# A change to a kernel

A Trainium2 kernel in Tile. Each change is traced through the code before it is run; then its result is given, and at the end why.

## The inputs

From the reference program:

~~~python
D_MODEL = 1024
BATCH = 1
SEQ = 1024
DEPTH = 1
MIX_WIDTH = D_MODEL
DA_WIDTH = MIX_WIDTH // 2
ML_WIDTH = MIX_WIDTH - DA_WIDTH
DA_HEADS = 4
DA_VDIM = DA_WIDTH // DA_HEADS
DA_QKDIM = DA_VDIM // 2
DA_QK_COLS = DA_HEADS * 2 * DA_QKDIM
ML_HEADS = 4
ML_DIM = ML_WIDTH // ML_HEADS
ML_CHUNK = 64
ML_CONV = 4
FFN_CONV = 3
D_FF = 2816
Q_BLOCK = 128
NORM_EPS = 1e-6
IN_SIZES = (DA_QK_COLS, DA_QK_COLS, DA_WIDTH, 2 * ML_WIDTH, ML_WIDTH, ML_WIDTH, ML_HEADS, ML_HEADS)
IN_COLS = DA_QK_COLS * 2 + DA_WIDTH + 4 * ML_WIDTH + 2 * ML_HEADS
kernel_name = "hybrid_diffattn_mlstm_convglu"
_first_inputs = setup_inputs
_narrow_inputs = setup_inputs
~~~

The reference program's inputs, by name, type and shape:

~~~text
x: float32 [1, 1024, 1024]
attn_norm_w: float32 [1, 1024]
w_in: float32 [1, 1024, 3592]
mlstm_conv_w: float32 [1, 4, 1024]
mlstm_conv_b: float32 [1, 1024]
mlstm_igate_b: float32 [1, 4]
mlstm_fgate_b: float32 [1, 4]
lambda_q1: float32 [1, 64]
lambda_k1: float32 [1, 64]
lambda_q2: float32 [1, 64]
lambda_k2: float32 [1, 64]
diff_norm_w: float32 [1, 128]
mlstm_norm_w: float32 [1, 512]
w_out: float32 [1, 1024, 1024]
ffn_norm_w: float32 [1, 1024]
w_up: float32 [1, 1024, 5632]
ffn_conv_w: float32 [1, 3, 5632]
ffn_conv_b: float32 [1, 5632]
w_down: float32 [1, 2816, 1024]
final_norm_w: float32 [1024]
~~~

## The kernel

This version passes the check below. Parts that the changes do not touch are left out, as marked.

~~~python
import math
from contextlib import ExitStack
import numpy as np
import concourse.bass as bass
import concourse.tile as tile
from concourse import bass_utils, mybir
from concourse._compat import with_exitstack
F32 = mybir.dt.float32
F32R = mybir.dt.float32r
I32 = mybir.dt.int32
AF = mybir.ActivationFunctionType
ALU = mybir.AluOpType
PSUM = bass.MemoryType.PSUM
P = 128
S = 1024
D = 1024
NT = S // P
KC = D // P
H = 4
DFF = 2816
NJ = DFF // P
EPS = 1e-6
LAM_INIT = 0.8 - 0.6 * math.exp(-0.3 * 0)
CK = 128 ** -0.5
BIG = 1.0e34
SLOPE = [2.0 ** (-8.0 * (h + 1) / H) for h in range(H)]
LEAD = 5
DLEAD = 4
LAST = ([0, 1, 2], [3])
HELD = 4
YB = 3
RSC = -2.0 ** -13
@with_exitstack
def tile_hybrid(ctx: ExitStack, tc: tile.TileContext, I: dict, out: bass.AP):
    nc = tc.nc
    V = nc.vector
    A = nc.scalar
    PE = nc.tensor
    GP = nc.gpsimd
    cp = ctx.enter_context(tc.tile_pool(name="cp", bufs=1))
    sp = ctx.enter_context(tc.tile_pool(name="sp", bufs=2))
    dp = ctx.enter_context(tc.tile_pool(name="dp", bufs=1, space=bass.MemoryType.DRAM))
    class Scope:
        def __init__(self, name, **kw):
            self.st = ExitStack()
            self.pool = self.st.enter_context(tc.tile_pool(name=name, bufs=1, reuse_waits="tile", **kw))
        def t(self, shape, dt=F32, tag=None, bufs=1):
            return self.pool.tile(shape, dt, name=tag, tag=tag, bufs=bufs)
        def close(self):
            self.st.close()
    wp = Scope("wp")
    def sm8(n=8, name="s8"):
        return sp.tile([P, n], F32, name=name, tag=name)
    def rsqrt(v, n, k=""):
        y = sm8(n, "rs_a" + k)
        V.tensor_scalar(y.bitcast(I32), v.bitcast(I32), -0.5, 1597463007.0, op0=ALU.mult, op1=ALU.add)
        for i in range(3):
            u = sm8(n, "rs_u" + k)
            V.tensor_tensor(u, y, y, op=ALU.mult)
            V.scalar_tensor_tensor(u, u, -0.5, v, op0=ALU.mult, op1=ALU.mult)
            y2 = sm8(n, f"rs_{i}" + k)
            V.scalar_tensor_tensor(y2, u, 1.5, y, op0=ALU.add, op1=ALU.mult)
            y = y2
        return y
    def meps(ss, n, width, k=""):
        v = sm8(n, "mv" + k)
        V.tensor_scalar(v, ss, 1.0 / width, EPS, op0=ALU.mult, op1=ALU.add)
        return v
    cst = cp.tile([P, 4, P], F32, name="cst")
    ident, tri, mask, sel = (cst[:, i, :] for i in range(4))
    par = cp.tile([P, 56], F32, name="par")
# ... lines 72 to 74 left out
    gb = cp.tile([P, 8], F32, name="gb")
    lm = cp.tile([64, 4], F32, name="lm")
    ones = cp.tile([P, P], F32, name="ones")
    GP.memset(ones, 1.0)
    fcw = cp.tile([P, 2 * NJ, 4], F32, name="fcw")
    first = cp.tile([P, 1], F32, name="first")
    A.activation(first, ones[:, 0:1], AF.Tanh)
    V.tensor_scalar(wos[:, 0:4], wos[:, 0:4], 1.0 - LAM_INIT, None, op0=ALU.mult)
    mixed = dp.tile([NT, P, D], F32, name="mixed")
    x2d = dp.tile([NT, P, D], F32, name="x2d")
    actd = dp.tile([NJ, P, S], F32, name="actd")
    def split(dst, src, loeng, scale=None):
        if scale is None:
            A.activation(dst[:, 0, :], src, AF.Copy)
            loeng.tensor_tensor(dst[:, 1, :], src, dst[:, 0, :].bitcast(F32), op=ALU.subtract)
        else:
            A.activation(dst[:, 0, :], src, AF.Copy, scale=scale)
            V.scalar_tensor_tensor(dst[:, 1, :], src, scale, dst[:, 0, :].bitcast(F32), op0=ALU.mult, op1=ALU.subtract)
    def wtile():
        return wp.t([P, 2, 512], F32R, "w", 8)
    HV = (slice(0, 512), slice(512, 1024))
    def wpiece(src, scale, loeng, alloc=wtile):
        f = wp.t([P, 1024], F32, "wf", 2)
        nc.sync.dma_start(f, src)
        hl = []
        for t in HV:
            dst = alloc()
            hl.append(dst)
            split(dst, f[:, t], loeng, scale)
        return hl
# ... lines 105 to 111 left out
    def getw(ahead):
        n = used[0]
        used[0] += 1
        while len(made) < min(n + 1 + ahead, len(specs)):
            made.append(wpiece(*specs[len(made)]))
        return made[n]
    def ahead(n):
        while len(made) < min(used[0] + n, len(specs)):
            made.append(wpiece(*specs[len(made)]))
    def mm3(ps, sh, sl, mh, ml, first, last):
        PE.matmul(ps, sh, mh, start=first, stop=False)
        PE.matmul(ps, sh, ml, start=False, stop=False)
        PE.matmul(ps, sl, mh, start=False, stop=last)
    def mm3b(ps, sh, sl, w, first, last):
        PE.matmul(ps, sh, w[:, 0, :], start=first, stop=False)
        PE.matmul(ps, sl, w[:, 0, :], start=False, stop=False)
        PE.matmul(ps, sh, w[:, 1, :], start=False, stop=last)
    px = Scope("px")
    pr0 = Scope("pr0", side="right")
    pq = Scope("pq", side="right")
    pa = Scope("pa", side="right")
    psA = Scope("psA", space=PSUM)
    flip = [0]
    def small(shape):
        flip[0] ^= 1
        return psA.t(shape, tag="sa" if flip[0] else "sb")
    def big(shape):
        return psA.t(shape, tag="big", bufs=2)
    def mmps():
        return psA.t([P, 512], tag="mm", bufs=2)
    def rotate(n):
        return (mmps, lambda: big([P, 512]), lambda: small([P, 512]))[n % 3]()
    def banks(n):
        if n % 2 == 0:
            b = [big([P, S]) for _ in range(2)]
            return [b[k // 2][:, HV[k % 2]] for k in range(4)]
        return [mmps(), mmps(), small([P, 512]), small([P, 512])]
    XS = [P, 2, 512]
    WHERE = {"B11": (0, 0), "B12": (0, 1), "B21": (1, 0), "B22": (1, 1)}
    xb, raw = {}, {}
    def xbt():
        return px.t(XS, F32R, "xb", 16)
    def load_raw(n, i, tile_, cuts=False):
        a, hf = WHERE[n]
        k = 4 * a + 2 * i
        for c in ([slice(0, 1), slice(1, 2)] if cuts else [slice(0, 2)]):
            nc.sync.dma_start(tile_[:, c, :], I["xT"][:, k + c.start:k + c.stop, HV[hf]])
            if cuts and c.start == 0:
                first_weights()
    def split_x(n, i, f):
        hi, lo = xbt(), xbt()
        for c in range(2):
            k = 4 * WHERE[n][0] + 2 * i + c
            A.activation(hi[:, c, :], f[:, c, :], AF.Copy, scale=anw[:, k:k + 1])
            V.scalar_tensor_tensor(lo[:, c, :], f[:, c, :], anw[:, k:k + 1], hi[:, c, :].bitcast(F32), op0=ALU.mult, op1=ALU.subtract)
        xb.setdefault(n, []).append((hi, lo))
    def block(n, kc):
        return tuple(t[:, kc % 2, :] for t in xb[n][kc // 2])
    def xpart(kc, hf):
        return block(("B11", "B21", "B12", "B22")[kc // 4 + 2 * hf], kc % 4)
    ssx = cp.tile([P, NT], F32, name="ssx")
    wgf = pa.t([P, 512], tag="s", bufs=1)
    wg = wgf[:, 0:KC * 8].rearrange("p (c g) -> p c g", g=8)
    def square(tt):
        f = pa.t([P, S], tag="gs") if tt in (1, 3) else pr0.t([P, S], tag="B0")
        nc.sync.dma_start(f, I["x"][tt])
        A.activation(f, f, AF.Square, accum_out=ssx[:, tt:tt + 1])
    def scale_raw(n):
        for i in range(2):
            for c in range(2):
                k = 4 * WHERE[n][0] + 2 * i + c
                x_ = raw[n][i][:, c, :]
                V.tensor_scalar(x_, x_, anw[:, k:k + 1], None, op0=ALU.mult)
    wl, wt_, wn = [], {}, [0]
    WAHEAD = 6
    def wload(*srcs, spare=False):
        f = pa.t([P, 1024], tag="ta", bufs=4) if spare else wp.t([P, 1024], F32, "wf", 2)
        for s_, t in zip(srcs, HV if len(srcs) == 2 else (slice(0, 1024),)):
            nc.sync.dma_start(f[:, t], s_)
        return f
    def wprep(n):
        while wn[0] < min(n, len(wl)):
            wl[wn[0]](wn[0])
            wn[0] += 1
    def wtake(k, ahead=WAHEAD):
        wprep(k + 1 + ahead)
        return wt_.pop(k)
    def put(k, src, loeng):
        wt_[k] = wtile()
        split(wt_[k], src, loeng)
    shared = {}
    def half_pair(k, j, hf):
        if k == 0:
            nc.sync.dma_start(shared["f"][:, HV[1]], I["w_st"][2][:, HV[0]])
        elif k == 8:
            shared["f"] = shared["f8"]
        elif j % 2 == 0:
            shared["f"] = wload(*(I["w_st"][2 * jj][:, HV[hf]] for jj in (j, j + 1)))
        f = shared["f"][:, HV[j % 2]]
        if k < 2:
            wt_[k] = wtile()
# ... lines 213 to 216 left out
    def first_weights():
        f = shared["f"] = wp.t([P, 1024], F32, "wf", 2)
        nc.sync.dma_start(f[:, HV[0]], I["w_st"][0][:, HV[0]])
    def o_piece(k, i):
        if i % 2 == 0:
            shared["f"] = wload(I["w_mv"][2, i // 2])
        put(k, shared["f"][:, HV[i % 2]], V)
    for hf in range(2):
        wl += [lambda k, j=j, hf=hf: half_pair(k, j, hf) for j in range(4)]
        wl += [lambda k, i=i: o_piece(k, i) for i in range(4 * hf, 4 * hf + 4)]
    PORD = {0: (7, 4, 5, 6, 3)}
    GT, UP = {}, {}
    def pair_piece(k, j, p):
        h0, h1 = HV
# ... lines 231 to 247 left out
    OORD = (7, 4, 5, 6, 3)
    held = {}
    def hold(i):
        d = held[i] = pr0.t([P, 1024], tag="B0") if i else pa.t([P, 1024], tag="ta", bufs=4)
        nc.sync.dma_start(d, I["w_mv"][0, i])
        return d
# ... lines 254 to 274 left out
    def sum_raw(d, x_, y):
        for i in range(2):
            (V if i else GP).tensor_tensor(raw[d][i], raw[x_][i], raw[y][i], op=ALU.subtract)
    def split_sum(n, src, alloc=xbt, loeng=V):
        for f in raw[src]:
            hi, lo = alloc(), alloc()
            A.activation(hi, f, AF.Copy)
            loeng.tensor_tensor(lo, f, hi.bitcast(F32), op=ALU.subtract)
            xb.setdefault(n, []).append((hi, lo))
    RAWT = {"B11": (pq, "mqk", 8), "B12": (pq, "mqk", 8), "B21": (pa, "ta", 4), "B22": (pa, "ta", 4)}
    def get_raw(n, i):
        sc, tag, b = RAWT[n]
        f = sc.t(XS, tag=tag, bufs=b)
        raw.setdefault(n, []).append(f)
        load_raw(n, i, f, (n, i) == ("B11", 0))
        return f
    for i in range(2):
        f = get_raw("B11", i)
        if i == 0:
            wprep(1)
        split_x("B11", i, f)
        wprep(2 + 2 * i)
    scale_raw("B11")
    nc.sync.dma_start(cst, I["cst"])
    nc.sync.dma_start(wg, I["wg"])
    wprep(6)
    for n in ("B21", "B12", "B22"):
        if n == "B22":
            shared["f8"] = wload(*(I["w_st"][2 * jj][:, HV[1]] for jj in (0, 1)))
        for i in range(2):
            f = get_raw(n, i)
        scale_raw(n)
        if n != "B12":
            split_sum(n, n)
        if n == "B12":
            sum_raw("B11", "B12", "B11")
        wprep(8)
    sum_raw("B12", "B22", "B12")
    sum_raw("B22", "B22", "B11")
    sum_raw("B21", "B21", "B22")
    square(0)
    UP[0] = px.t(XS, tag="xb", bufs=16).rearrange("p c t -> p (c t)")
    nc.sync.dma_start(UP[0], I["w_st"][1])
    for tt in range(1, NT):
        square(tt)
    nc.sync.dma_start(gb, I["gb"].partition_broadcast(P))
    nc.sync.dma_start(lm, I["lm"])
    nc.sync.dma_start(fcw, I["fcw"])
    wg16 = pa.t([P, KC, 16], F32R, "wg16")
    V.tensor_copy(wg16[:, :, 0:8], wg)
    V.tensor_tensor(wg16[:, :, 8:16], wg, wg16[:, :, 0:8].bitcast(F32), op=ALU.subtract)
    rstd = cp.tile([P, NT], F32, name="rstd")
    rstdc = cp.tile([P, NT], F32, name="rstdc")
    rstdh = cp.tile([P, NT], F32, name="rstdh")
    RB = pr0.t([P, S], tag="RB")
    def stats():
        r = rsqrt(meps(ssx, NT, D), NT)
        V.tensor_copy(rstd, r)
        V.tensor_scalar(rstdc, r, CK, None, op0=ALU.mult)
        V.tensor_scalar(rstdh, r, 0.5, None, op0=ALU.mult)
        for hf in range(2):
            rbp = small([P, 512])
            for i in range(4):
                tt = hf * 4 + i
                PE.transpose(rbp[:, i * P:(i + 1) * P], rstd[:, tt:tt + 1].broadcast_to([P, P]), ident)
            A.activation(RB[:, hf * 512:(hf + 1) * 512], rbp, AF.Copy)
    def st_mm(ps, w, kc, hf):
        wt = w[kc // 4]
        k = slice(kc % 4 * P, (kc % 4 + 1) * P)
        mm3(ps, wt[:, 0, k], wt[:, 1, k], *xpart(kc, hf), kc == 0, kc == KC - 1)
    PROD = {1: "B11", 2: "B21", 3: "B22", 4: "T4", 5: "T1", 6: "T2", 7: "T3"}
    G = [pq.t([P, S], tag="mqk", bufs=8) for _ in range(4)]
    U = {}
    Tt = [pq.t([P, 2, 512], tag="Tt", bufs=4) for _ in range(4)]
    gs = pa.t([16, S], tag="gs")
    nprod = [0]
    def add(dst, src, ps):
        V.tensor_tensor(dst, src, ps, op=ALU.add)
    def qk_mm(ps, w, p, kc):
        k = slice(kc * P, (kc + 1) * P)
        mm3(ps, w[:, 0, k], w[:, 1, k], *block(PROD[p], kc), kc == 0, kc == 3)
    def tok(tiles, tt):
        return tiles[tt // 2][:, tt % 2, :]
    def od_mm(p, k, n):
        pss = banks(n)
        for kc in range(4):
            w = wtake(k + kc)
            sh, sl = block(PROD[p], kc)
            for tt in range(4):
                t = slice(tt * P, (tt + 1) * P)
                mm3b(pss[tt], sh[:, t], sl[:, t], w, kc == 0, kc == 3)
        return pss
    def gates_mm(*blocks):
        gp = small([16, 512])
        for n, (b, c0) in enumerate(blocks):
            for kc in range(4):
                for m, x_ in enumerate(block(b, kc)):
                    PE.matmul(gp, wg16[:, c0 + kc, :], x_, start=(n, kc, m) == (0, 0, 0), stop=(n, kc, m) == (len(blocks) - 1, 3, 1))
        return gp
    k = 0
    for p in (1, 2):
        for j in (0, 2):
            pss = [rotate(p + j // 2 + 1 if p == 1 else 4 - j // 2) for _ in range(2)]
            ws = [wtake(k + i, 4 if k == 0 else WAHEAD) for i in range(2)]
            for kc in range(4):
                for ps, w in zip(pss, ws):
                    qk_mm(ps, w, p, kc)
            for i in range(2):
                g0, g1 = (G[j + i][:, t] for t in HV)
                if p == 1:
                    A.activation(g1, pss[i], AF.Copy)
                else:
                    add(g0, g1, pss[i])
            k += 2
        pss = od_mm(p, k, p)
        k += 4
        for tt in range(4):
            if p == 1:
                A.activation(tok(Tt, 4 + tt), pss[tt], AF.Copy)
            else:
                add(tok(Tt, tt), tok(Tt, 4 + tt), pss[tt])
        if p == 1:
            split_sum("T4", "B21", loeng=GP)
            split_sum("T3", "B12", lambda: pr0.t(XS, F32R, "vda", 4))
        gp = gates_mm(("B11", 0) if p == 1 else ("B21", 4))
        if p == 1:
            V.tensor_copy(gs[:, HV[0]], gp)
            V.tensor_copy(gs[:, HV[1]], gp)
            split_sum("T1", "B11")
        else:
            add(gs[:, HV[0]], gs[:, HV[0]], gp)
            split_sum("T2", "B22")
    def conv_qk(ct, u):
        V.tensor_tensor(u, u, RB, op=ALU.mult)
        acc = pa.t([P, S], tag="ta", bufs=4)
        A.activation(acc, u, AF.Identity, bias=mcb[:, ct:ct + 1], scale=mcw[:, ct, 3:4])
        for d in (1, 2, 3):
            V.scalar_tensor_tensor(acc[:, d:], u[:, :S - d], mcw[:, ct, 3 - d:4 - d], acc[:, d:], op0=ALU.mult, op1=ALU.add)
        A.activation(u, acc, AF.Silu)
    def sums(p, first, g1, u0, u1, ps):
        if first == 7:
            todo = {4: [(u0, u1)], 5: [(u1, u1), (g1, g1)], 6: [(u0, u0), (u1, u1), (g1, g1)], 3: [(g1, g1)]}
        else:
            todo = {6: [(g1, g1)], 7: [(u0, g1)], 5: [(u1, u0), (g1, g1)], 4: [(u0, u0)], 3: [(g1, g1)]}
        if (first, p) == (7, 7):
            add(u1, g1, ps)
            return
        for dst, src in todo[p]:
            add(dst, src, ps)
    for j in range(4):
        order = PORD.get(j, (6, 7, 5, 4, 3))
        U[j] = pq.t([P, S], tag="mqk", bufs=8)
        for n, p in enumerate(order):
            ps = rotate(5 * j + n)
            w = wtake(k)
            k += 1
            for kc in range(4):
                qk_mm(ps, w, p, kc)
            sums(p, order[0], G[j][:, HV[1]], *(U[j][:, t] for t in HV), ps)
            if (j, p) == (0, 6):
                stats()
        if j == 0:
            gp = gates_mm(("T1", 0), ("B22", 4))
            add(gs[:, HV[1]], gs[:, HV[1]], gp)
        conv_qk(2 * j, G[j])
        conv_qk(2 * j + 1, U[j])
        if j == 0:
            for tt in range(4):
                A.activation(tok(Tt, tt), tok(Tt, tt), AF.Tanh, scale=rstdh[:, tt:tt + 1])
    mq, mk = [[(G if ct % 2 == 0 else U)[ct // 2] for ct in r] for r in (range(4), range(4, 8))]
    def reload(n, tags):
        for i, tag in enumerate(tags):
            f = (pr0 if tag == "B0" else pa).t(XS, tag=tag)
            load_raw(n, i, f)
            split_x(n, i, f)
    vda = []
    def vda_scale():
        for tt in (4, 5, 6, 7, 0, 1, 2, 3):
            A.activation(tok(vda, tt), tok(vda, tt), AF.Copy, scale=rstd[:, tt:tt + 1])
        ahead(1)
    def od_product(n):
        p = OORD[n]
        pss = od_mm(p, k + 4 * n, n)
        if p == 7:
            vda.extend(pr0.t([P, 2, 512], tag="vda", bufs=4) for _ in range(4))
        with tc.high_priority():
            for tt in (2, 3, 0, 1) if n % 2 else range(4):
                sums(p, 7, tok(Tt, 4 + tt), tok(vda, tt), tok(vda, 4 + tt), pss[tt])
    od_product(0)
    od_product(1)
    gtp = small([P, NT, 16])
    for tt in range(NT):
        PE.transpose(gtp[:, tt, :], gs[:, tt * P:(tt + 1) * P], ident[0:16, 0:16])
    gt = pa.t([P, 512], tag="s", bufs=1)[:, 0:NT * 16].rearrange("p (t g) -> p t g", g=16)
    V.tensor_copy(gt, gtp)
    ga = pa.t([P, NT, 8], tag="ga")
    V.tensor_tensor(ga, gt[:, :, 0:8], gt[:, :, 8:16], op=ALU.add)
    V.tensor_tensor(ga, ga, rstd.unsqueeze(2).broadcast_to([P, NT, 8]), op=ALU.mult)
    V.tensor_tensor(ga, ga, gb.unsqueeze(1).broadcast_to([P, NT, 8]), op=ALU.add)
    def c32(name, pool=cp):
        return cp.tile([P, NT * H], F32, name=name) if pool is cp else pa.t([P, NT * H], tag=name)
    def v3(a):
        return a.rearrange("p (t h) -> p t h", h=H)
    it, lf, tmp = c32("it", pa), c32("lf", pa), c32("gtmp", pa)
    V.tensor_copy(v3(it), ga[:, :, 0:4])
    zf = ga[:, :, 4:8]
    V.scalar_tensor_tensor(v3(tmp), zf, -1.0, zf, op0=ALU.mult, op1=ALU.max)
    A.activation(tmp, tmp, AF.Exp, scale=-1.0)
    A.activation(tmp, tmp, AF.Ln, bias=1.0)
    V.scalar_tensor_tensor(v3(lf), zf, 0.0, v3(tmp), op0=ALU.min, op1=ALU.subtract)
    xb["B11"], xb["B21"], xb["B12"] = [], [], []
    reload("B11", ("gs", "gs"))
    od_product(2)
    reload("B21", ("gs", "gs"))
    od_product(3)
    reload("B12", ("gs", "gs"))
    rows, rowi = (pa.t([H, S], tag="ta", bufs=4) for _ in range(2))
    for dst, src in ((rows, lf), (rowi, it)):
        for hf in range(2):
            rp = small([H, 512])
            for i in range(4):
                tt = hf * 4 + i
                PE.transpose(rp[:, i * P:(i + 1) * P], src[:, tt * H:(tt + 1) * H], ident)
            V.tensor_copy(dst[:, hf * 512:(hf + 1) * 512], rp)
    V.tensor_tensor_scan(rowi, rows, rowi, 0.0, op0=ALU.add, op1=ALU.max)
    vda_scale()
    od_product(4)
    mwd = dp.tile([2, NT, H * P], F32, name="mwd")
    def to_rows(k, src):
        tp = small([NT * H, P])
        PE.transpose(tp, src, ident)
        r = pa.t([P, 512], tag="s", bufs=1)[0:NT * H, 0:P]
        V.tensor_copy(r, tp)
        nc.sync.dma_start(mwd[k].rearrange("t (h l) -> (t h) l", h=H), r)
    mbp = small([P, 2, 32])
    for tt in range(NT):
        PE.transpose(mbp[:, 0, tt * H:(tt + 1) * H], rowi[:, tt * P:(tt + 1) * P], ident[0:H, 0:H])
    PE.matmul(mbp[:, 1, :], tri, lf, start=True, stop=True)
    mb = pa.t([P, 2, 32], tag="mb")
    V.tensor_copy(mb, mbp)
    mep = small([P, 2, 32])
    PE.matmul(mep, sel, mb, start=True, stop=True)
    me = pa.t([P, 2, 32], tag="me")
    V.tensor_copy(me, mep)
    Me = c32("Me", pa)
    Mt, gg, wprev, wst, wla, emt = (c32(n) for n in ("Mt", "gg", "wprev", "wst", "wla", "emt"))
    V.tensor_tensor(Mt, mb[:, 0, :], mb[:, 1, :], op=ALU.subtract)
    to_rows(0, Mt)
    V.tensor_tensor(gg, it, mb[:, 1, :], op=ALU.subtract)
    V.tensor_tensor(Me, me[:, 0, :], me[:, 1, :], op=ALU.subtract)
    V.tensor_tensor(wst, gg, Me, op=ALU.subtract)
    A.activation(wst, wst, AF.Exp)
    GP.memset(wprev[:, :H], 0.0)
    V.tensor_tensor(wprev[:, H:], me[:, 0, :28], Mt[:, H:], op=ALU.subtract)
    A.activation(wprev[:, H:], wprev[:, H:], AF.Exp)
    to_rows(1, wprev)
    V.tensor_tensor(wla[:, H:], me[:, 0, :28], Me[:, H:], op=ALU.subtract)
    A.activation(wla[:, H:], wla[:, H:], AF.Exp)
    A.activation(emt, mb[:, 0, :], AF.Exp, scale=-1.0)
    lpr = cp.tile([64, 2], F32, name="lpr")
    V.tensor_tensor(lpr, lm[:, 0:2], lm[:, 2:4], op=ALU.mult)
    lps = small([P, 2])
    PE.matmul(lps, ones[0:64, :], lpr, start=True, stop=True)
    le = cp.tile([P, 2], F32, name="le")
    A.activation(le, lps, AF.Exp)
    nlam = cp.tile([P, 1], F32, name="nlam")
    V.tensor_scalar(nlam, le[:, 1:2], le[:, 0:1], -LAM_INIT, op0=ALU.subtract, op1=ALU.add)
    for tt in range(4, 8):
        A.activation(tok(Tt, tt), tok(Tt, tt), AF.Tanh, scale=rstdh[:, tt:tt + 1])
    pa.close()
    pb = Scope("pb", side="right")
    def mv_proj(w, tts, banks=None):
        pss = [b() for b in banks] if banks else [mmps() for _ in tts]
        for kc in range(KC):
            wt = w[kc // 2][kc % 2]
            for ps, tt in zip(pss, tts):
                t = slice(tt % 4 * P, (tt % 4 + 1) * P)
                sh, sl = xpart(kc, tt // 4)
                mm3b(ps, sh[:, t], sl[:, t], wt, kc == 0, kc == KC - 1)
        return zip(pss, tts)
    ORDER = ([0, 1], [2], [3], [4], [5], [6], [7])
    Cst = pb.t([P, 2, H, 129], tag="Cst")
    vext = []
    def mlstm_chunk(tt):
        ts_ = slice(tt * P, (tt + 1) * P)
        cs = slice(tt * H, (tt + 1) * H)
        DT, nf = pb.t([P, H, P], tag="DT", bufs=2), pb.t([P, H, P], tag="nf", bufs=2)
        ve = vext[tt // 2]
        Co, Cn = Cst[:, (tt + 1) % 2], Cst[:, tt % 2]
        nc.sync.dma_start(DT.rearrange("p h l -> p (h l)"), mwd[0, tt].partition_broadcast(P))
        V.tensor_tensor(DT, DT, mask.unsqueeze(1).broadcast_to([P, H, P]), op=ALU.add)
        for h in range(H):
            A.activation(DT[:, h, :], DT[:, h, :], AF.Exp, bias=gg[:, tt * H + h:tt * H + h + 1], scale=-1.0)
        if tt > 0:
            qw = pb.t([P, H, P], tag="qw")
            nc.sync.dma_start(qw.rearrange("p h l -> p (h l)"), mwd[1, tt].partition_broadcast(P))
            for h in range(H):
                V.tensor_tensor(qw[:, h, :], qw[:, h, :], mq[h][:, ts_], op=ALU.mult)
        if tt < NT - 1:
            kw = pb.t([P, H, P], tag="kw")
            ktp = psA.t([P, H, P], tag="sa")
            for h in range(H):
                PE.transpose(ktp[:, h, :], mk[h][:, ts_], ident)
            V.tensor_tensor(kw, ktp, wst[:, cs].unsqueeze(2).broadcast_to([P, H, P]), op=ALU.mult)
            cup = big([P, H, 256])
            for h in range(H):
                PE.matmul(cup[:, h, 0:129], kw[:, h, :], ve[:, tt % 2, h, :], start=True, stop=True)
            if tt == 0:
                V.tensor_copy(Cn, cup[:, :, 0:129])
# ... lines 584 to 587 left out
        for h in range(H):
            PE.matmul(stp[:, h, :], mk[h][:, ts_], mq[h][:, ts_], start=True, stop=True)
        V.tensor_tensor(DT, stp, DT, op=ALU.mult)
        dsb = sm8(4, "dsb")
        ss = sm8(4, "mss")
        nump = big([P, H, 256])
        for h in range(H):
            PE.matmul(nump[:, h, 0:129], DT[:, h, :], ve[:, tt % 2, h, :], start=True, stop=tt == 0)
            if tt > 0:
                PE.matmul(nump[:, h, 0:129], qw[:, h, :], Co[:, h, :], start=False, stop=True)
        V.tensor_copy(dsb, nump[:, :, 128])
        for h in range(H):
            A.activation(nf[:, h, :], nump[:, h, 0:128], AF.Square, accum_out=ss[:, h:h + 1])
        den, r = sm8(4, "den"), sm8(4, "mr")
        V.scalar_tensor_tensor(den, dsb, -1.0, dsb, op0=ALU.mult, op1=ALU.max)
        V.tensor_tensor(den, den, emt[:, cs], op=ALU.max)
        V.reciprocal(r, den)
        v = sm8(4, "mlv")
        V.tensor_tensor(v, r, r, op=ALU.mult)
        V.tensor_tensor(v, v, ss, op=ALU.mult)
        y = rsqrt(meps(v, 4, 128, "m"), 4, "m")
        f = sm8(4, "mlf")
        V.scalar_tensor_tensor(f, y, 0.5, r, op0=ALU.mult, op1=ALU.mult)
# ... lines 611 to 617 left out
        for ps, tt in mv_proj(w, tts, (bank, bank) if tts == ORDER[0] else None):
# ... lines 619 to 629 left out
    B0 = pr0.t([P, S], tag="B0")
# ... lines 631 to 633 left out
    def qk_units(h):
        hd = Head()
        def alloc():
            for n in ("qs0", "qs1", "ks0", "ks1", "kl"):
                setattr(hd, n, pat.t([P, S], F32R, n, 2))
        def proj(which, hf):
            if hf == 0:
                if which == "q":
# ... lines 642 to 663 left out
    def attn_scores(h, qt):
        hd = heads[h]
        L = (qt + 1) * P
# ... lines 667 to 688 left out
    def attn_out(h, qt):
        e = st[h]
        L = (qt + 1) * P
# ... lines 692 to 709 left out
        A.activation(o, ops, AF.Square, accum_out=e["ss"][:, qt:qt + 1])
# ... lines 711 to 716 left out
        V.tensor_tensor(v, r0, r0, op=ALU.mult)
# ... lines 718 to 720 left out
        V.tensor_tensor(f, y, r0, op=ALU.mult)
        o = e["O", q0 // 4][:, q0 % 4:q0 % 4 + n, :]
        GP.tensor_tensor(o, o, f.unsqueeze(2).broadcast_to([P, n, P]), op=ALU.mult)
        nc.sync.dma_start(mixed[q0:q1, :, h * P:(h + 1) * P].rearrange("t p d -> p t d"), o)
    x2 = []
    def mixT(tt, half, bank):
        m = pmx.t([P, 512], tag="mx", bufs=2)
        nc.sync.dma_start(m, mixed[tt, :, half * 512:(half + 1) * 512])
        tps = bank()
        for i in range(4):
            PE.transpose(tps[:, i * P:(i + 1) * P], m[:, i * P:(i + 1) * P], ident)
        t = pmx.t([P, 2, 512], F32R, "mxT", 2)
        A.activation(t[:, 0, :], tps, AF.Copy)
        V.tensor_tensor(t[:, 1, :], tps, t[:, 0, :].bitcast(F32), op=ALU.subtract)
        return t
    def oproj(t, w, hf, ps):
        for i in range(4):
            k = slice(i * P, (i + 1) * P)
            mm3b(ps, t[:, 0, k], t[:, 1, k], w[i][hf], i == 0, i == 3)
    w_oml = []
    def add_proj(tt, t, w):
        xx = x2[tt]
        for hf in range(2):
            ps = mmps()
            oproj(t, w, hf, ps)
            c = slice(hf * 512, (hf + 1) * 512)
            V.tensor_tensor(xx[:, c], xx[:, c], ps, op=ALU.add)
    def load_x2(tt):
        xx = px2.t([P, D], tag="x2a" if tt < 4 else "x2b", bufs=4)
        nc.sync.dma_start(xx, I["x"][tt])
        x2.append(xx)
    def oml_unit(tt):
        if tt == 0:
            w_oml.extend(getw(0) for i in range(4))
        load_x2(tt)
        add_proj(tt, mixT(tt, 1, mmps), w_oml)
# ... lines 757 to 784 left out
    V.tensor_scalar(fnw, fnw, RSC, None, op0=ALU.mult)
    def rms(xx, sq):
        ss = sm8(1, "ss2")
        A.activation(sq, xx, AF.Square, accum_out=ss)
        return newton(meps(ss, 1, D, "x"))
    def newton(v):
        y = sm8(1, "rx_0")
        V.tensor_scalar(y.bitcast(I32), v.bitcast(I32), -0.5, 1597463007.0, op0=ALU.mult, op1=ALU.add)
        for i, c in enumerate((3.0, 12.0, 768.0)):
            u, y2 = sm8(1, "rx_u"), sm8(1, f"rx_{i + 1}")
            V.scalar_tensor_tensor(u, y, v, y, op0=ALU.mult, op1=ALU.mult)
            V.scalar_tensor_tensor(y2, u, -c, y, op0=ALU.add, op1=ALU.mult)
            y = y2
        return y
    ys = {}
    def norm2a(tt):
        xx = x2[tt]
        nc.sync.dma_start(x2d[tt], xx)
        y = ys[tt] = px2.t([P, D], tag="y2", bufs=YB)
        r = rms(xx, y)
        V.scalar_tensor_tensor(y, xx, r, fnw, op0=ALU.mult, op1=ALU.mult)
    BS = [P, 4, 512]
    hb = {n: tuple(ph0.t(BS, F32R, "hb", 4) for _ in range(2)) for n in ("B11", "B21")}
    TS = [P, 2, 512]
    raw = {n: [phn.t(TS, tag="raw", bufs=5) for _ in range(2)] for n in ("R1", "R2")}
    def norm2b(tt):
        y = ys.pop(tt)
        hf, q = tt // 4, slice(tt % 4 * P, (tt % 4 + 1) * P)
        tps = big([P, KC, P]) if tt < NT - 1 else None
        t0, t1 = (tps[:, 0:4, :], tps[:, 4:8, :]) if tps is not None else (small([P, 4, P]) for _ in range(2))
        for i, tp in enumerate((t0, t1)):
            for c in range(4):
                kc = 4 * i + c
                PE.transpose(tp[:, c, :], y[:, kc * P:(kc + 1) * P], ident)
        t0, t1 = ([t[:, 0:2, :], t[:, 2:4, :]] for t in (t0, t1))
        if hf == 0:
            for n, r, tp in (("B11", "R1", t0), ("B21", "R2", t1)):
                for i in range(2):
                    hi, lo = (b[:, 2 * i:2 * i + 2, q] for b in hb[n])
                    A.activation(hi, tp[i], AF.Copy)
                    A.activation(raw[r][i][:, :, q], tp[i], AF.Copy)
                    V.tensor_tensor(lo, tp[i], hi.bitcast(F32), op=ALU.subtract)
            return
        if tt == 4:
            hb["B22"] = tuple(phn.t(BS, F32R, "B22" + n) for n in "hl")
            raw.update({n: [px2.t(TS, tag="x2a", bufs=4) for _ in range(2)] for n in ("R3", "R4")})
        for i in range(2):
            r1, r2, r3, r4 = (raw[n][i][:, :, q] for n in ("R1", "R2", "R3", "R4"))
            V.tensor_tensor(r1, t0[i], r1, op=ALU.subtract)
            V.tensor_tensor(r3, t1[i], r1, op=ALU.subtract)
        for i in range(2):
            r1, r2, r3, r4 = (raw[n][i][:, :, q] for n in ("R1", "R2", "R3", "R4"))
            hi, lo = (b[:, 2 * i:2 * i + 2, q] for b in hb["B22"])
            A.activation(r4, t1[i], AF.Copy)
            A.activation(hi, t1[i], AF.Copy)
            V.tensor_tensor(r4, r4, t0[i], op=ALU.subtract)
            V.tensor_tensor(lo, t1[i], hi.bitcast(F32), op=ALU.subtract)
            GP.tensor_tensor(r2, r2, r3, op=ALU.subtract)
    lot = [lambda: phn.t(TS, F32R, "raw", 5), lambda: px2.t(TS, F32R, "x2a", 4)]
    place = iter([0, 1, 1, 1, 1, 0, 0, 0])
    def split_sum(n):
        hb[n] = [], []
        for f in raw[{"T1": "R1", "T2": "R3", "T3": "R4", "T4": "R2"}[n]]:
            hi, lo = phn.t(TS, F32R, "th", 8), lot[next(place)]()
            A.activation(hi, f, AF.Copy)
            V.tensor_tensor(lo, f, hi.bitcast(F32), op=ALU.subtract)
            hb[n][0].append(hi)
            hb[n][1].append(lo)
    def block(n, kc):
        h, l = hb[n]
        return tuple(b[kc // 2][:, kc % 2, :] if isinstance(b, list) else b[:, kc, :] for b in hb[n])
    PROD = {1: "B11", 2: "B21", 3: "B22", 4: "T4", 5: "T1", 6: "T2", 7: "T3"}
    order = [(1, 0), (2, 0), (1, 1), (2, 1)] + [(p, j) for j in range(2) for p in (6, 7, 5, 4, 3)]
    order += [(p, j) for j in range(2, NJ) for p in (1, 2, 6, 7, 5, 4, 3)]
    gate, upw, sums, wsp = {}, {}, {}, {}
    def prep(n):
        p, j = order[n]
        h0, h1 = HV
        if p == 1:
            gate[j] = wp.t([P, 1024], F32, "wf", 2)
            nc.sync.dma_start(gate[j], I["w_up"][j, 0])
            src = gate[j][:, h0]
        elif p == 2:
            src = gate[j][:, h1]
        else:
            if j not in upw:
                g, u = gate[j], pf.t([P, 1024], F32, "wu", 2)
                nc.sync.dma_start(u, I["w_up"][j, 1])
                s1, s2 = (pf.t([P, 512], F32, "s", 4) for _ in range(2))
                GP.tensor_tensor(s1, u[:, h0], u[:, h1], op=ALU.add)
                GP.tensor_tensor(s2, s1, g[:, h0], op=ALU.subtract)
                GP.tensor_tensor(u[:, h0], g[:, h0], u[:, h0], op=ALU.subtract)
                upw[j] = u
                sums[j] = (s1, s2)
            if p == 3:
                GP.tensor_tensor(gate[j][:, h1], gate[j][:, h1], sums[j][1], op=ALU.subtract)
            src = {3: gate[j][:, h1], 4: upw[j][:, h1], 5: sums[j][0], 6: sums[j][1], 7: upw[j][:, h0]}[p]
        dst = wsp[n] = wtile()
        split(dst, src, V if j < 2 or p < 3 else GP)
    prepped = [0]
    def prep_to(n):
        while prepped[0] < min(n, len(order)):
            prep(prepped[0])
            prepped[0] += 1
    UG, UU = {}, {}
    def product(n):
        p, j = order[n]
        prep_to(n + 1)
        w = wsp.pop(n)
        ps = (mmps, lambda: big([P, 512]), lambda: small([P, 512]))[n % 3 if n >= 4 else n % 2]()
        for kc in range(4):
            k = slice(kc * P, (kc + 1) * P)
            mm3(ps, w[:, 0, k], w[:, 1, k], *block(PROD[p], kc), kc == 0, kc == 3)
        if p == 1:
            UG[j] = px2.t([P, S], tag="x2b", bufs=4)
        elif p == 7:
            UU[j] = px2.t([P, S], tag="x2b", bufs=4)
        g0, g1 = (UG[j][:, t] for t in HV)
        u0, u1 = (UU[j][:, t] for t in HV) if j in UU else (None, None)
        if p == 1:
            A.activation(g1, ps, AF.Copy)
        for dst, src in {2: [(g0, g1)], 6: [(g1, g1)], 7: [(u0, g1)], 5: [(u1, u0), (g1, g1)], 4: [(u0, u0)], 3: [(g1, g1)]}.get(p, []):
            V.tensor_tensor(dst, src, ps, op=ALU.add)
        if p == 3:
            gated(j)
    def conv(j, which, u):
        cw = fcw[:, which * NJ + j, :]
        y = px2.t([P, S], tag="y2", bufs=YB)
        A.activation(y, u, AF.Identity, bias=cw[:, 3:4], scale=cw[:, 2:3])
        V.scalar_tensor_tensor(y[:, 1:], u[:, :S - 1], cw[:, 1:2], y[:, 1:], op0=ALU.mult, op1=ALU.add)
        V.scalar_tensor_tensor(y[:, 2:], u[:, :S - 2], cw[:, 0:1], y[:, 2:], op0=ALU.mult, op1=ALU.add)
        return y
    def gated(j):
        yg = conv(j, 0, UG.pop(j))
        A.activation(yg, yg, AF.Silu)
        yu = conv(j, 1, UU.pop(j))
        V.tensor_tensor(yg, yg, yu, op=ALU.mult)
        (A if j == NJ - 1 else nc.sync).dma_start(actd[j], yg)
    w_da = [getw(0) for i in range(4)]
    bank = lambda: small([P, 512])
    units = [(tt, 1, w_oml) for tt in range(NT - HELD, NT)] + [(tt, 0, w_da) for tt in range(NT)]
    for tt in range(NT - HELD, NT):
        load_x2(tt)
    nxt = mixT(*units[0][:2], mmps)
    for n, (tt, half, w) in enumerate(units):
        if n == HELD:
            prep_to(2)
        cur = nxt
        if n + 1 < len(units):
            nxt = mixT(*units[n + 1][:2], bank)
        add_proj(tt, cur, w)
        if half == 0:
            norm2a(tt)
            if tt:
                norm2b(tt - 1)
    prep_to(4)
    for n in range(4):
        product(n)
        if n == 0:
            with tc.high_priority():
                norm2b(NT - 1)
    pmx.close()
    pf = Scope("pf")
    for n, b in enumerate(("T2", "T3", "T1", "T4")):
        split_sum(b)
        prep_to(5 + n)
    for n in range(4, len(order)):
        prep_to(n + LEAD)
        product(n)
    wdown, acts = (v.rearrange("(i k) p c -> k p i c", k=2) for v in (I["w_down"], actd))
    FAM = {"A11": (acts, 0, 0), "A12": (acts, 1, 0), "A21": (acts, 0, 1), "A22": (acts, 1, 1)}
    FAM.update({"B11": (wdown, 0, 0), "B12": (wdown, 0, 1), "B21": (wdown, 1, 0), "B22": (wdown, 1, 1)})
    CH = (range(0, 6), range(6, 11))
    blk = {}
    def load(tl, *parts):
        for at, c, name, i0, i1 in parts:
            src, k, h = FAM[name]
            lo = CH[c][0]
            nc.sync.dma_start(tl[:, at:at + i1 - i0, :], src[k, :, lo + i0:lo + i1, HV[h]])
            for i in range(i0, i1):
                blk[c, name, i] = tl[:, at + i - i0, :]
    def hbt():
        return ph0.t(BS, F32R, "hb", 4).bitcast(F32)
    load(hbt(), (0, 0, "A11", 0, 4))
    load(hbt(), (0, 0, "B11", 0, 4))
    load(hbt(), (0, 0, "A11", 4, 6), (2, 0, "B11", 4, 6))
    load(hbt(), (0, 0, "A12", 0, 4))
    pf.close()
    px2.close()
    phn.close()
    pd = Scope("pd")
    def fam(tag, n=6):
        return pd.t([P, n, 512], tag=tag)
    x2 = [pd.t([P, D], tag="x2", bufs=8) for _ in range(NT)]
    fin = pd.t([P, D], tag="fin")
    acc = {(1, tt): pd.t([P, 512], tag="acc1", bufs=4) for tt in range(4)}
    w2 = [pd.t([P, 2, 512], F32R, "w2", 2) for _ in range(2)]
    f1, f2 = fam("f1", 4), fam("f2", 4)
    acc.update({(7, tt): pd.t([P, 512], tag="acc7", bufs=4) for tt in range(4)})
    f3, f4, f5, f6 = (fam(f"f{i}") for i in (3, 4, 5, 6))
    load(f1, (0, 0, "B21", 0, 4))
    for i in range(0, 6, 2):
        load(f4, (i, 0, "B12", i, i + 2))
        load(f3, (i, 0, "A21", i, i + 2))
    load(f2, (0, 0, "A12", 4, 6), (2, 0, "B21", 4, 6))
    load(f5, (0, 0, "B22", 0, 6))
    for tt in range(4):
        nc.sync.dma_start(x2[tt], x2d[tt])
    load(f6, (0, 0, "A22", 0, 6))
    for tt in range(4, NT):
        nc.sync.dma_start(x2[tt], x2d[tt])
    nc.sync.dma_start(fin, I["final_norm"].partition_broadcast(P))
    V.tensor_scalar(fin, fin, RSC, None, op0=ALU.mult)
    OPS = {1: ("A11", "B11"), 2: ("A12", "B21"), 7: ("A11", "B12"), 5: ("A21", "B11"), 6: ("A11", "B11"), 4: ("A22", "B21"), 3: ("A12", "B22")}
    SUMS = {2: (("B11", "B12", "B11", ALU.subtract), ("A11", "A11", "A21", ALU.subtract)),
            7: (("B12", "B22", "B12", ALU.subtract), ("A21", "A21", "A22", ALU.add)),
            6: (("A11", "A22", "A11", ALU.subtract), ("B11", "B22", "B11", ALU.subtract)),
            4: (("B21", "B21", "B11", ALU.subtract), ("A12", "A12", "A11", ALU.subtract))}
    steps = [(c, p, i) for c in range(2) for p in (1, 2, 7, 5, 6, 4, 3) for i in range(len(CH[c]))]
    dops, ext = {}, []
    dp_ = [0]
    def dprep_to(n):
        while dp_[0] < min(n, len(steps)):
            c, p, i = steps[dp_[0]]
            for dst, x, y, op in SUMS.get(p, ()):
                (V if (c, p, dst) == (0, 2, "B11") else GP).tensor_tensor(blk[c, dst, i], blk[c, x, i], blk[c, y, i], op=op)
            last = (c, p) == (1, 3) and i > 2
            if last and not ext:
                e4, e3 = pd.t([P, 6, 512], F32R, "f4"), pd.t([P, 6, 512], F32R, "f3")
                ext.extend([e4[:, 0:2, :], e4[:, 2:4, :], e4[:, 4:6, :], e3[:, 0:2, :]])
            at = (lambda: w2.pop(0) if w2 else pd.t([P, 2, 512], F32R, "w2", 2)) if dp_[0] % 5 == 4 else wtile
            dops[dp_[0]] = [ext.pop(0) if last else at() for _ in range(2)]
            for dst, name in zip(dops[dp_[0]], OPS[p]):
                split(dst, blk[c, name, i], V)
            dp_[0] += 1
    def dmm(ps, k, tt, first, last):
        s_, m_ = dops[k]
        t = slice(tt * P, (tt + 1) * P)
        mm3b(ps, s_[:, 0, t], s_[:, 1, t], m_, first, last)
    def add(dst, x, y=None):
        V.tensor_tensor(dst, dst if y is None else x, x if y is None else y, op=ALU.add)
    def evac(c, p, tt, ps):
        h0, h1 = HV
# ... lines 1028 to 1030 left out
        elif p in (1, 7):
            add(acc[p, tt], ps)
        for dst in {1: [c11], 2: [c11], 5: [c12, c22], 6: [acc[1, tt]], 4: [c21], 3: [c12]}.get(p, ()):
# ... lines 1034 to 1040 left out
    def half(tt, h, part):
        j = pd.t([P, 512], tag="junk", bufs=2)
        A.activation(j, x2[tt][:, HV[h]], AF.Square, accum_out=part)
    part1, part2 = cp.tile([P, NT], F32, name="part1"), cp.tile([P, NT], F32, name="part2")
    def half1(tt, h):
        half(tt, h, part1[:, tt:tt + 1])
        xx = x2[tt][:, HV[h]]
        GP.tensor_tensor(xx, xx, fin[:, HV[h]], op=ALU.mult)
# ... lines 1049 to 1053 left out
        for tt in tts:
# ... lines 1055 to 1062 left out
        for i, tt in enumerate(tts):
# ... lines 1064 to 1073 left out
        c, p, _ = steps[k]
# ... lines 1075 to 1123 left out
    def stat(w):
        return w.reshape(KC, P, -1, P).transpose(2, 1, 0, 3)
    def mov(w):
        return w.reshape(4, 2, P, 512).transpose(0, 2, 1, 3).reshape(4, P, 1024)
# ... lines 1128 to 1135 left out
    wu = np.asarray(i["w_up"])[0]
    a["w_up"] = np.stack([stat(wu[:, :DFF]), stat(wu[:, DFF:])], 1).reshape(NJ, 2, P, 1024)
    a["w_down"] = np.asarray(i["w_down"])[0].reshape(NJ, P, 1024)
    def col(v):
        return np.asarray(v).reshape(-1, P).T
# ... lines 1141 to 1157 left out
def kernel(**inputs):
    import concourse.bacc as _bacc
    from concourse.bass_utils import run_bass_kernel_spmd as _run
    arrays = {f"in_{k}_dram": v for k, v in layout(inputs).items()}
    nc = _bacc.Bacc("TRN2", target_bir_lowering=False, num_devices=1)
    I = {k[3:-5]: nc.dram_tensor(k, v.shape, mybir.dt.from_np(v.dtype), kind="ExternalInput").ap() for k, v in arrays.items()}
    out = nc.dram_tensor("out_0_dram", (NT, P, D), F32, kind="ExternalOutput").ap()
    with tile.TileContext(nc) as tc:
        tile_hybrid(tc, I, out)
    r = _run(nc, [arrays], core_ids=[0])
    return r.results[0]["out_0_dram"].reshape(1, S, D)
~~~

## The check

Each version is built for the chip and then run in the instruction-level simulator with its race detector on. The run must end, and the outputs must be finite and agree with the reference within bounds. A version can fail by a data race, a semaphore race, a deadlock, NaN or inf, wrong values, a read of memory that it has not written, or a refusal by the build. The simulator fills memory that was never written with NaN and refuses most reads of bytes that still belong to an earlier tile. Tile gives a tile its slot at its first write; tiles of one tag take their slots in the order in which the code first writes them, while other ready work may be reordered; a deadlock over slots is found when the kernel is built.

## Change 1, to the kernel above

~~~diff
--- before.py
+++ after.py
@@ -315,8 +315,12 @@
     square(0)
     UP[0] = px.t(XS, tag="xb", bufs=16).rearrange("p c t -> p (c t)")
     nc.sync.dma_start(UP[0], I["w_st"][1])
-    for tt in range(1, NT):
-        square(tt)
+    SQ = {(2, 2): 1, 2: 1, (0, 0, 7): 1, (0, 0, 4): 1, (0, 0, 5): 1, (0, 0, 6): 1}
+    left = list(range(1, NT))
+    def squares(n):
+        for _ in range(n):
+            square(left.pop(0))
+    squares(1)
     nc.sync.dma_start(gb, I["gb"].partition_broadcast(P))
     nc.sync.dma_start(lm, I["lm"])
     nc.sync.dma_start(fcw, I["fcw"])
@@ -376,6 +380,7 @@
         for j in (0, 2):
             pss = [rotate(p + j // 2 + 1 if p == 1 else 4 - j // 2) for _ in range(2)]
             ws = [wtake(k + i, 4 if k == 0 else WAHEAD) for i in range(2)]
+            squares(SQ.get((p, j), 0))
             for kc in range(4):
                 for ps, w in zip(pss, ws):
                     qk_mm(ps, w, p, kc)
@@ -387,6 +392,7 @@
                     add(g0, g1, pss[i])
             k += 2
         pss = od_mm(p, k, p)
+        squares(SQ.get(p, 0))
         k += 4
         for tt in range(4):
             if p == 1:
@@ -428,10 +434,11 @@
             ps = rotate(5 * j + n)
             w = wtake(k)
             k += 1
+            squares(SQ.get((0, j, p), 0))
             for kc in range(4):
                 qk_mm(ps, w, p, kc)
             sums(p, order[0], G[j][:, HV[1]], *(U[j][:, t] for t in HV), ps)
-            if (j, p) == (0, 6):
+            if (j, p) == (0, 3):
                 stats()
         if j == 0:
             gp = gates_mm(("T1", 0), ("B22", 4))
@@ -854,28 +861,35 @@
         h, l = hb[n]
         return tuple(b[kc // 2][:, kc % 2, :] if isinstance(b, list) else b[:, kc, :] for b in hb[n])
     PROD = {1: "B11", 2: "B21", 3: "B22", 4: "T4", 5: "T1", 6: "T2", 7: "T3"}
-    order = [(1, 0), (2, 0), (1, 1), (2, 1)] + [(p, j) for j in range(2) for p in (6, 7, 5, 4, 3)]
-    order += [(p, j) for j in range(2, NJ) for p in (1, 2, 6, 7, 5, 4, 3)]
+    order = [(1, 0), (2, 0), (1, 1), (2, 1), (1, 2)] + [(p, j) for j in range(2) for p in (6, 7, 5, 4, 3)]
+    order += [(p, j) for j in range(2, NJ) for p in (1, 2, 6, 7, 5, 4, 3) if (p, j) != (1, 2)]
     gate, upw, sums, wsp = {}, {}, {}, {}
+    def up_sums(j):
+        h0, h1 = HV
+        g, u = gate[j], pf.t([P, 1024], F32, "wu", 2)
+        nc.sync.dma_start(u, I["w_up"][j, 1])
+        s1, s2 = (pf.t([P, 512], F32, "s", 4) for _ in range(2))
+        GP.tensor_tensor(s1, u[:, h0], u[:, h1], op=ALU.add)
+        GP.tensor_tensor(s2, s1, g[:, h0], op=ALU.subtract)
+        GP.tensor_tensor(u[:, h0], g[:, h0], u[:, h0], op=ALU.subtract)
+        upw[j] = u
+        sums[j] = (s1, s2)
     def prep(n):
         p, j = order[n]
         h0, h1 = HV
-        if p == 1:
+        if (p == 1) != (j == 2) and p < 3:
             gate[j] = wp.t([P, 1024], F32, "wf", 2)
             nc.sync.dma_start(gate[j], I["w_up"][j, 0])
+        if p == 1 and j == 2:
+            src = pf.t([P, 512], F32, "s", 4)
+            nc.sync.dma_start(src, I["w_up"][j, 0][:, h0])
+        elif p == 1:
             src = gate[j][:, h0]
         elif p == 2:
             src = gate[j][:, h1]
         else:
             if j not in upw:
-                g, u = gate[j], pf.t([P, 1024], F32, "wu", 2)
-                nc.sync.dma_start(u, I["w_up"][j, 1])
-                s1, s2 = (pf.t([P, 512], F32, "s", 4) for _ in range(2))
-                GP.tensor_tensor(s1, u[:, h0], u[:, h1], op=ALU.add)
-                GP.tensor_tensor(s2, s1, g[:, h0], op=ALU.subtract)
-                GP.tensor_tensor(u[:, h0], g[:, h0], u[:, h0], op=ALU.subtract)
-                upw[j] = u
-                sums[j] = (s1, s2)
+                up_sums(j)
             if p == 3:
                 GP.tensor_tensor(gate[j][:, h1], gate[j][:, h1], sums[j][1], op=ALU.subtract)
             src = {3: gate[j][:, h1], 4: upw[j][:, h1], 5: sums[j][0], 6: sums[j][1], 7: upw[j][:, h0]}[p]
@@ -938,17 +952,20 @@
             if tt:
                 norm2b(tt - 1)
     prep_to(4)
+    pmx.close()
+    pf = Scope("pf")
     for n in range(4):
         product(n)
         if n == 0:
             with tc.high_priority():
+                prep_to(6)
                 norm2b(NT - 1)
-    pmx.close()
-    pf = Scope("pf")
     for n, b in enumerate(("T2", "T3", "T1", "T4")):
         split_sum(b)
-        prep_to(5 + n)
-    for n in range(4, len(order)):
+        prep_to(6 + n)
+        if n == 0:
+            product(4)
+    for n in range(5, len(order)):
         prep_to(n + LEAD)
         product(n)
     wdown, acts = (v.rearrange("(i k) p c -> k p i c", k=2) for v in (I["w_down"], actd))
@@ -983,11 +1000,10 @@
     acc.update({(7, tt): pd.t([P, 512], tag="acc7", bufs=4) for tt in range(4)})
     f3, f4, f5, f6 = (fam(f"f{i}") for i in (3, 4, 5, 6))
     load(f1, (0, 0, "B21", 0, 4))
-    for i in range(0, 6, 2):
-        load(f4, (i, 0, "B12", i, i + 2))
-        load(f3, (i, 0, "A21", i, i + 2))
+    load(f4, (0, 0, "B12", 0, 6))
+    load(f5, (0, 0, "B22", 0, 6))
     load(f2, (0, 0, "A12", 4, 6), (2, 0, "B21", 4, 6))
-    load(f5, (0, 0, "B22", 0, 6))
+    load(f3, (0, 0, "A21", 0, 6))
     for tt in range(4):
         nc.sync.dma_start(x2[tt], x2d[tt])
     load(f6, (0, 0, "A22", 0, 6))
~~~

### Trace

1. The hunks, in order.
   - Squares 1..7 are no longer issued in a block. `squares(1)` issues one, and the rest go through `SQ` at (2,2), at 2, and at (0,0,7), (0,0,4), (0,0,5), (0,0,6). `square` itself is unchanged: tag "gs" of `pa` for tt 1 and 3, tag "B0" of `pr0` otherwise, both with one buffer.
   - Three call sites are added: after `wtake` in the p loop, after `od_mm`, and in the j loop.
   - `stats()` moves from (0,6) to (0,3).
   - `order` gets (1,2) as its fifth entry; `up_sums` is factored out; the j = 2 gate half goes through an "s" tile.
   - `pmx.close()` and `pf` move ahead of the first four products; `prep_to(6)` is added; `product(4)` moves early.
   - The loads of f4, f5, f3 become whole six-piece loads in a new order.

2. Count of squares: 1 + 1 + 1 + 4 = 7, and `left` holds 1..7, so nothing pops from an empty list and nothing stays behind. By hand: `squares(1)` gives tt = 1. For p = 1, the keys (1,0), (1,2) and 1 are absent. For p = 2, (2,0) is absent, (2,2) gives tt = 2, and key 2 after `od_mm` gives tt = 3. Then j = 0 runs `PORD[0]` = (7,4,5,6,3), giving tt = 4, 5, 6, 7 at 7, 4, 5, 6. `stats()` comes at 3, the last product of j = 0, so all eight columns of `ssx` are written ahead of it in the code.

3. Is anything read from `stats` before its new place? `RB` is first read in `conv_qk(0, ...)`, and `rstdh` in the Tanh after it. Both follow the j = 0 products. The move of `stats` closes there.

4. Which slots do the moved squares take? Evens and tt = 5, 7 use "B0" of `pr0`. Their tiles are each written by a DMA and read by one Square, so they follow one another freely. The other printed users of "B0" are `hold`, whose calls are in left-out lines, and the later `B0` tile. Nothing further is claimed there.

5. tt = 1 and tt = 3 use `pa.t([P, S], tag="gs")`. `Scope.t` defaults to `bufs=1`, so the tag has one slot. Who else has it? `gs = pa.t([16, S], tag="gs")`. A slot is given at the first write, and the first write of `gs` is `V.tensor_copy(gs[:, HV[0]], gp)` under `if p == 1`. Before the change the order of first writes was square 1, square 3, `gs`, and both squares ended before `gs` began. Now it is square 1, `gs` (p = 1), square 3 (after `od_mm` of p = 2).

6. When does `gs` give the slot back? Its accesses after p = 1 are `add(gs[:, HV[0]], gs[:, HV[0]], gp)` at p = 2, which comes after the square(3) call in the code, `add(gs[:, HV[1]], ...)` after j = 0, and last `PE.transpose(gtp[:, tt, :], gs[:, tt * P:(tt + 1) * P], ident[0:16, 0:16])` after `od_product(1)`. So the DMA of `square(3)` into its tile must wait until the eight `gtp` transposes are done.

7. Could that merely be late rather than circular, since ready work may be reordered past the stalled DMA? The question is whether `gtp` depends on square 3.
   - `ssx[:, 3:4]` is written by the Square of that tile.
   - `stats()` reads the whole of `ssx` in `meps(ssx, NT, D)`, and so `rstd` waits for square 3.
   - The transposes into `rbp` read `rstd[:, tt:tt + 1]`, so each `rbp` tile is first written only after square 3.
   - `rbp = small([P, 512])` is called twice; `flip` alternates, so one tile is "sa" and the other "sb", each tag with one buffer.
   - `gtp = small([P, NT, 16])` is a later tile of one of these two tags. Its first write comes after the first write and the release of that `rbp`, whichever parity it has.

   The circle is: square 3 waits for the release of `gs`; `gs` is released by the `gtp` transposes; `gtp` waits for its PSUM slot behind `rbp`; `rbp` waits for `rstd`; `rstd` waits for square 3.

8. Can any other slot open the circle? "gs" has no second buffer, and the changed lines leave `tt in (1, 3)` as it was. Reordering among other work does not help, because tiles of one tag keep the code's order of first writes: `gs` at p = 1 precedes square 3, and `rbp` precedes `gtp`. Both links are fixed by the code, so the cycle is present on every schedule, and it is met at build.

9. The FFN hunk. `(p == 1) != (j == 2) and p < 3`: true for (1, j≠2) and (2,2), false for (1,2) and (2, j≠2). So `gate[2]` is loaded at (2,2), ahead of its `up_sums(2)`. The (1,2) source is a separate "s" tile, written by its DMA before `split`. Tag "s" has 4 buffers: (1,2), then s1, s2 of j = 0, then s1 of j = 1; s2 of j = 1 is fifth and waits only for the split of (1,2). That closes.

10. `pf` is opened before `prep_to(6)`, which reaches `order[4]` = (1,2) and `order[5]` = (6,0), both needing `pf`. `product(4)` uses block B11, which `norm2b(3)` finished. Tag "x2b" has 4 slots: UG[0], UG[1], UG[2], UU[0]; UU[1] follows `gated(0)`. Pending "w" tiles peak at 6 of 8.

11. The loads: `CH[0]` has six members, the tiles are [P, 6, 512], and `blk` gets i = 0..5 for each family, as before. Only the order changes, and each of f3, f4, f5 has a tag of its own at that point.

12. Weighing: steps 9 to 11 show no fault. The circle of step 7 is certain and lies in the first phase. The forecast is a deadlock over the one "gs" slot, with square 3 queued behind the live gates tile, found when the kernel is built.

Verdict before the run: it deadlocks (chance of passing: 4 in 100).

### Result

The version deadlocked.

~~~text
DeadlockException: Deadlock detected!
Tile gs_553 (needed by I-554, InstDMACopy from kernel.py::177) is waiting for a slot of tag 'gs' (without tag= or offset=, a tile's tag is its name) of pool 'pa' (bufs=1); all of that tag's slots are held by gs_231.
Tile B0_995 (needed by I-996, InstDMACopy from kernel.py::252) is waiting for a slot of tag 'B0' (without tag= or offset=, a tile's tag is its name) of pool 'pr0' (bufs=1); all of that tag's slots are held by B0_831.
Tile wf_1033 (needed by I-1034, InstDMACopy from kernel.py::190) is waiting for a slot of tag 'wf' (without tag= or offset=, a tile's tag is its name) of pool 'wp' (bufs=2); all of that tag's slots are held by wf_829, wf_939.
Tile mm_903 (needed by I-907, InstMatmult from kernel.py::122) is waiting for a slot of tag 'mm' (without tag= or offset=, a tile's tag is its name) of pool 'psA' (bufs=2); all of that tag's slots are held by mm_776, mm_828.
Tile big_992 (needed by I-1001, InstMatmult from kernel.py::122) is waiting for a slot of tag 'big' (without tag= or offset=, a tile's tag is its name) of pool 'psA' (bufs=2); all of that tag's slots are held by big_793, big_921.
Tile w_904 (needed by I-905, InstActivation from kernel.py::88) is waiting for a slot of tag 'w' (without tag= or offset=, a tile's tag is its name) of pool 'wp' (bufs=8); all of that tag's slots are held by w_538, w_620, w_760, w_777, w_812, w_838, w_870, w_887.
If the tiles on a line above must be live at the same time, raise bufs= for their tag or give some of them another tag.
  line 1181, in kernel: with tile.TileContext(nc) as tc:
~~~

## Trying a fix

Steps 5 to 7 found this fault: gs_553 is the tile of square(3), its copy I-554 stands at line 177, and gs_231 is the live gates tile. The other waiting tiles hang behind that circle. Square 3 needs another tag; "B0" already serves its neighbours 2 and 4.

~~~diff
--- before.py
+++ after.py
@@ -174,5 +174,5 @@
     wg = wgf[:, 0:KC * 8].rearrange("p (c g) -> p c g", g=8)
     def square(tt):
-        f = pa.t([P, S], tag="gs") if tt in (1, 3) else pr0.t([P, S], tag="B0")
+        f = pa.t([P, S], tag="gs") if tt == 1 else pr0.t([P, S], tag="B0")
         nc.sync.dma_start(f, I["x"][tt])
         A.activation(f, f, AF.Square, accum_out=ssx[:, tt:tt + 1])
~~~

Square 1 is the only square in "gs" now, and it precedes the gates tile, so square 3 no longer waits for the gtp transposes. In "B0" its tile stands between squares 2 and 4, with one copy and one Square, and adds no space. The message shows B0_831 and B0_995 as that tag's latest tiles, neither copied at line 177, so the neighbouring squares found slots. The remaining risk is a later fault in the FFN or down phase that the deadlock hid. Chance of passing: 84 in 100.

The patched version passed the check.

The pass confirms that moving square 3 off "gs" cures the fault; the patched version was not run on a chip. Squares 2, 3 and 4 now share the one "B0" slot, so each of their copies waits for the last use of the tile ahead of it. No other printed place needs mending. The forecast's "neither copied at line 177" is unsupported: the message gives a copy line only for B0_995, 252. So the message alone does not show that the neighbouring squares found slots. The calls of `hold`, which also takes "B0", are in left-out lines, so that this tag has no circle of its own rests on the pass. That the other waits "hang behind that circle" is likely, not shown.

## Why change 1 failed

The deciding rule is Tile's: a one-buffer tag passes on at first write, in the code's order, and only once the tile ahead of it has been used for the last time. Here that last use needs the later tile's own result.

Before the change, squares 1 and 3 were both issued before the gates tile was first written, so neither could wait for it.

On a chip. The build stops while the instructions are being ordered, so no program exists and nothing reaches a chip.

The trace in hindsight. Steps 5 to 7 decided it.

Step 1's "The loads of f4, f5, f3 become whole six-piece loads" is false for f5: it was already `(0, 0, "B22", 0, 6)` and only moved. Step 11's "Only the order changes" is false for f4 and f3: three two-piece loads each become one.

Step 10's "Pending "w" tiles peak at 6 of 8" holds only if the tile just popped is counted: `wsp` itself holds five at most (1 to 5 after `prep_to(6)`, then n to n+4).

Step 7 holds, though `gates_mm(("T1", 0), ("B22", 4))` after j = 0 meets `rbp` before `gtp` does, and its sum goes into `gs` too. Step 4 left the `hold` calls open, in left-out lines. Step 5's answer to who else has the tag is incomplete: the `reload` calls with `("gs", "gs")` take it too, but they come after `gtp` in the code and are not part of the circle.

The first build stopped before anything ran. The patched version's pass covers the lines of steps 9 to 11 together; no run tested one of those hunks alone.

To carry over. When a load into a shared one-buffer tag moves later, list that tag's first writes in the new order and check whether the tile now ahead of it can be released without that load's result, PSUM tags included.
